# A change to a kernel

A Trainium2 kernel in Tile. Each change is traced through the code before it is run; then its result is given, and at the end why.

## The inputs

From the reference program:

~~~python
D_MODEL = 1024
BATCH = 1
SEQ = 1024
DEPTH = 1
GRID_W = 64
CTX_LEN = 256
N_BRANCH = 4
BRANCH_W = D_MODEL // 4
S5_GROUP = 16
S5_GROUPS = BRANCH_W // S5_GROUP
S5_STATE = 64
NA_HEAD_DIM = 64
NA_HEADS = BRANCH_W // NA_HEAD_DIM
NA_WIN_ROWS = 8
NA_WIN_COLS = 16
NA_SCALE = NA_HEAD_DIM ** -0.5
CONV_W = 3
CHUNK = 128
SGU_GROUPS = 4
SGU_GROUP_W = BRANCH_W // SGU_GROUPS
D_FF = 4 * D_MODEL
N_MOD = 6
EPS = 1e-6
NEG_INF = -1e30
N_SLOTS = 9
IN_W = N_SLOTS * BRANCH_W + N_BRANCH * D_MODEL
SPLIT_IDX = tuple(BRANCH_W * k for k in range(1, N_SLOTS + 1))
kernel_name = 'hybrid_diffusion_parallel_mixer'
_first_inputs = setup_inputs
_narrow_inputs = setup_inputs
~~~

The reference program's inputs, by name, type and shape:

~~~text
x: float32 [1, 1024, 1024]
c: float32 [1, 1024]
ctx: float32 [1, 256, 1024]
c_ctx: float32 [1024]
ada_w: float32 [1, 1024, 6144]
ada_b: float32 [1, 6144]
norm_g: float32 [1, 2, 1024]
final_g: float32 [1024]
w_in: float32 [1, 1024, 6400]
w_branch: float32 [1, 4, 256, 1024]
w_out: float32 [1, 1024, 1024]
s5_lam_re: float32 [1, 2, 16, 64]
s5_lam_im: float32 [1, 2, 16, 64]
s5_log_dt: float32 [1, 2, 16]
s5_b_re: float32 [1, 2, 16, 64, 16]
s5_b_im: float32 [1, 2, 16, 64, 16]
s5_c_re: float32 [1, 2, 16, 16, 64]
s5_c_im: float32 [1, 2, 16, 16, 64]
s5_d: float32 [1, 256]
s5_glu_w: float32 [1, 256, 256]
s5_glu_b: float32 [1, 256]
na_rpb: float32 [1, 4, 15, 31]
conv_w: float32 [1, 3, 256]
sgu_ln_g: float32 [1, 256]
sgu_ln_b: float32 [1, 256]
sgu_w: float32 [1, 4, 128, 128]
sgu_b: float32 [1, 4, 128]
w_ff1: float32 [1, 1024, 4096]
w_ff2: float32 [1, 4096, 1024]
~~~

## The kernel

This version passes the check below. Parts that the changes do not touch are left out, as marked.

~~~python
import math
from contextlib import ExitStack
import numpy as np
import concourse.bass as bass
import concourse.tile as tile
from concourse import mybir
from concourse.masks import make_identity
from concourse._compat import with_exitstack
F32 = mybir.dt.float32
F32R = mybir.dt.float32r
I32 = mybir.dt.int32
AF = mybir.ActivationFunctionType
# ... lines 13 to 17 left out
L = 1024
LC = 256
NK = 8
EPS = 1e-6
NEG = -1e30
MAGIC = 12582912.0
TWO_PI = 2.0 * math.pi
PI_LO = 3.1415925
def _parts(value, bits):
    out = []
    rest = value
    for b in bits:
        m, e = math.frexp(rest)
        p = math.ldexp(math.floor(m * (1 << b)), e - b)
        out.append(p)
        rest -= p
# ... lines 34 to 39 stand in the diff
LN2_PARTS = _parts(math.log(2.0), (11, 12))
@with_exitstack
def tile_backbone(ctx: ExitStack, tc: tile.TileContext, a: dict, out: bass.AP):
    nc = tc.nc
    V = nc.vector
    S = nc.scalar
    G = nc.gpsimd
    T = nc.tensor
    def pool(name, **kw):
        return tc.tile_pool(name=name, bufs=kw.pop("bufs", 1), **kw)
    def tt(o, x, y, op):
        V.tensor_tensor(out=o, in0=x, in1=y, op=op)
    def ts(o, x, s1, op0, s2=None, op1=None, eng=None):
        kw = {} if op1 is None else {"op1": op1}
        (eng or V).tensor_scalar(out=o, in0=x, scalar1=s1, scalar2=s2, op0=op0, **kw)
    def stt(o, x, s, y, op0, op1):
        V.scalar_tensor_tensor(out=o, in0=x, scalar=s, in1=y, op0=op0, op1=op1)
    def split(hi, lo, src):
        S.activation(hi, src, AF.Copy)
        tt(lo, src, hi.bitcast(F32), ALU.subtract)
    def mm3(acc, w, x, start, stop):
        T.matmul(acc, w[0], x[0], start=start, stop=False)
        T.matmul(acc, w[0], x[1], start=False, stop=False)
# ... lines 63 to 69 stand in the diff
    ones = const.tile([128, 128], F32, name="ones")
    V.memset(ones, 1.0)
    onec = ones[:, 0:1]
    sil = const.tile([128, NK, 2], F32, name="sil")
    ngt = const.tile([128, 2, NK], F32, name="ngt")
    fgt = const.tile([128, NK], F32, name="fgt")
    adab = const.tile([128, 6 * NK], F32, name="adab")
    mod0 = const.tile([128, 2, 2, NK], F32, name="mod0")
    modl = []
    for i in range(4):
        modl.append(const.tile([128, NK], F32, name=f"modl{i}"))
    ud = dram.tile([16, 16, 8, 160], F32, name="ud")
    yd = dram.tile([16, 16, 8, 128], F32, name="yd")
# ... lines 83 to 88 stand in the diff
        ts(y.bitcast(I32), y.bitcast(I32), -1, ALU.mult, 0x5F3759DF, ALU.add)
        yield
        for _ in range(3):
            tt(q, y, y, ALU.mult)
            yield
            stt(q, q, -0.5, v, ALU.mult, ALU.mult)
            yield
            stt(y, q, 1.5, y, ALU.add, ALU.mult)
            yield
    def rsqrt_table(y, v, q):
        V.reciprocal(y, v)
        S.activation(y, y, AF.Sqrt)
        tt(q, y, y, ALU.mult)
        stt(q, q, -0.5, v, ALU.mult, ALU.mult)
        stt(y, q, 1.5, y, ALU.add, ALU.mult)
    def rsqrt(y, v, q, beside=()):
        for _ in rsqrt_steps(y, v, q):
            next(beside, END) if beside else None
    def fexp(o, x, t1, t2, ti):
        ts(t1, x, 1.0 / math.log(2.0), ALU.mult, MAGIC, ALU.add)
        yield
        ts(t1, t1, -MAGIC, ALU.add)
        yield
        stt(t2, t1, -LN2_PARTS[0], x, ALU.mult, ALU.add)
        yield
        stt(t2, t1, -LN2_PARTS[1], t2, ALU.mult, ALU.add)
        yield
        stt(t2, t1, -LN2_PARTS[2], t2, ALU.mult, ALU.add)
        ts(t1, t1, -127.0, ALU.max, 127.0, ALU.min)
        yield
        ts(o, t2, 1.0 / 5040.0, ALU.mult, 1.0 / 720.0, ALU.add)
        ts(t1, t1, 127.0, ALU.add)
        yield
        V.tensor_copy(ti, t1)
        for n in (120.0, 24.0, 6.0, 2.0, 1.0, 1.0):
            tt(o, o, t2, ALU.mult)
            yield
            ts(o, o, 1.0 / n, ALU.add)
            if n == 120.0:
                ts(ti, ti, 23, ALU.logical_shift_left)
# ... lines 129 to 131 left out
    def together(*chains):
        chains = list(chains)
        while chains:
            chains = [c for c in chains if next(c, END) is not END]
    def load_chunk(src, dma=None):
        raw = wpool.tile([128, 1024], F32, tag="raw", name="raw")
        (dma or nc.sync).dma_start(raw, src)
        return raw
    def load_w(src, shape):
        raw = load_chunk(src)
        hi = wpool.tile([128, 1024], F32R, tag="whi", name="whi")
        lo = wpool.tile([128, 1024], F32R, tag="wlo", name="wlo")
        split(hi, lo, raw)
        pat = dict(k=shape)
        return (hi.rearrange("p (k c) -> p k c", **pat), lo.rearrange("p (k c) -> p k c", **pat))
    def w_in(chunk):
        return load_w(a["w_in"][chunk], 8)
    right = ExitStack()
    P_al = right.enter_context(pool("p_al", side="right"))
    P_y = right.enter_context(pool("p_y", bufs=2, side="right", reuse_waits="tile"))
    alh = P_al.tile([128, NK, L], F32R, name="alh")
    all_ = P_al.tile([128, NK, L], F32R, name="all")
    psS = ExitStack()
    pq = psS.enter_context(tc.tile_pool(name="psS", bufs=1, space=PSUM, reuse_waits="tile"))
# ... lines 156 to 159 left out
    def ps_mm():
        return pp.tile([128, 512], F32, tag="mm", name="mm")
    def ps_t():
        return pp.tile([128, 512], F32, tag="t", name="pt")
    def ps_s():
        return pp.tile([128, 1024], F32, tag="s", name="sc", bufs=1)
    P_r = ExitStack()
    acp = P_r.enter_context(pool("p_ac", side="right"))
    ach = acp.tile([128, NK, LC], F32R, name="ach")
    acl = acp.tile([128, NK, LC], F32R, name="acl")
    P_v = ExitStack()
    pv = P_v.enter_context(pool("p_v"))
    vtok = pv.tile([128, 10, 256], F32, name="vtok")
    kctx = [pv.tile([128, LC], F32R, name=f"kctx{h}") for h in range(4)]
# ... lines 174 to 194 stand in the diff
        q = st.tile([128, ntile], F32, name=f"{tagp}_q")
        ts(v, ss, 1.0 / D, ALU.mult, EPS, ALU.add)
        if table:
            rsqrt_table(y, v, q)
        else:
            rsqrt(y, v, q, beside)
        return y
    def diag(st, y, t, bufs=2):
        dg = st.tile([128, 128], F32, tag="dg", name="dg", bufs=bufs)
        ts(dg, ident, y[:, t : t + 1], ALU.mult)
        return dg
    def bcast_rows(st, y, n, ps):
        rb = ps()
        for t in range(n):
            T.matmul(rb[:, t * 128 : (t + 1) * 128], ones, diag(st, y, t), start=True, stop=True)
        return rb
    def s5_params(prm):
        names = "dt z0 z1 t1 t2 mg den cr ci a0 a1 b0 b1".split()
        q = {n: s5p.tile([128, 16], F32, name=f"s5_{n}") for n in names}
        ti = s5p.tile([128, 16], I32, name="s5_ti")
        yield from fexp(q["dt"], ld, q["t1"], q["t2"], ti)
# ... lines 216 to 219 left out
        def angle(i, t1, t2):
            ts(t1, q["z1"], 1.0 / TWO_PI, ALU.mult, 0.25 * i, ALU.add)
            yield
            ts(t1, t1, MAGIC, ALU.add)
            yield
            ts(t1, t1, -MAGIC, ALU.add)
            yield
            x = q["z1"]
            for p in PI_PARTS:
                stt(t2, t1, -p, x, ALU.mult, ALU.add)
                yield
                x = t2
            if i:
                ts(t2, t2, 0.5 * math.pi, ALU.add)
                yield
            ts(sc[:, i], t2, -PI_LO, ALU.max, PI_LO, ALU.min)
        def den():
# ... lines 237 to 241 left out
            V.reciprocal(q["den"], q["den"])
        r8 = s5p.tile([128, 16], F32, name="r8")
        def magnitude():
            yield from fexp(q["mg"], q["z0"], q["t1"], q["t2"], ti)
# ... lines 246 to 260 left out
        def powers():
# ... lines 262 to 266 left out
            for n in (1, 2, 4):
                br = pwr[:, n : n + 1].to_broadcast([128, n, 16]) if n > 1 else pwr[:, 1:2]
                bi = pwi[:, n : n + 1].to_broadcast([128, n, 16]) if n > 1 else pwi[:, 1:2]
                t0, t1 = ta[:, 0, :n], ta[:, 1, :n]
# ... lines 271 to 289 left out
        def phasors():
            steps = [(sc[:, 1], sc[:, 0])] + [(e1r[:, i], e1i[:, i]) for i in range(2)] + [(epr[:, i], epi[:, i]) for i in range(8)]
# ... lines 292 to 300 left out
        def scale():
            yield
            ts(q["dt"], pwr[:, 1], -1.0, ALU.add)
            tt(q["b0"], pwi[:, 1], li, ALU.mult)
            yield
            tt(q["cr"], q["dt"], lr, ALU.mult)
            tt(q["ci"], pwi[:, 1], lr, ALU.mult)
            yield
            tt(q["cr"], q["cr"], q["b0"], ALU.add)
            tt(q["dt"], q["dt"], li, ALU.mult)
            yield
            tt(q["cr"], q["cr"], q["den"], ALU.mult)
            tt(q["ci"], q["ci"], q["dt"], ALU.subtract)
            yield
            tt(q["ci"], q["ci"], q["den"], ALU.mult)
# ... lines 316 to 350 left out
    class Norm:
# ... lines 352 to 356 left out
        def square(self, k):
            sq = st.tile([128, 512], F32, tag="sqa" if k == 0 else "sq", name="sq", bufs=1 if k == 0 else 2)[:, : self.n]
            if self.eng is G:
                G.tensor_tensor(out=sq, in0=self.src(k), in1=self.src(k), op=ALU.mult)
            else:
                S.activation(sq, self.src(k), AF.Square)
            self.sqs.append(sq)
        def add(self, eng=None):
            (eng or self.eng).tensor_tensor(out=self.sqs[0], in0=self.sqs[0], in1=self.sqs.pop(1), op=ALU.add)
        def sums(self, ks=range(NK), eng=None):
# ... lines 367 to 370 left out
        def total(self):
            for i, v in enumerate(self.sqs):
                for t in range(self.ntile):
                    T.matmul(self.ss[:, t : t + 1], v[:, t * 128 : (t + 1) * 128], onec,
                             start=(i == 0 and t == 0), stop=(i == 1 and t == self.ntile - 1))
        def rstd(self, beside=()):
            self.y = finish_rstd(st, self.ss[:, : self.ntile], self.ntile, self.tagp, beside=beside)
        def diags(self):
            self.dgs = [diag(st, self.y, t, 4) for t in range(self.ntile)]
        def spread(self):
            self.rb = self.ps()[:, : self.n]
            for t, dg in enumerate(self.dgs):
                T.matmul(self.rb[:, t * 128 : (t + 1) * 128], ones, dg, start=True, stop=True)
# ... lines 384 to 386 left out
    def x_mod(nrm, c0, ks, between=None):
        def scale(k):
            stt(nrm.src(k), nrm.src(k), mod0[:, 0, 1, k : k + 1], nrm.rb, ALU.mult, ALU.mult)
        scale(ks[0])
        for i, k in enumerate(ks):
# ... lines 392 to 395 left out
            hi, lo = alh[:, k, c0 : c0 + 512], all_[:, k, c0 : c0 + 512]
# ... lines 397 to 399 left out
    def c_mod(ks):
        rb = n1.rb
        def scale(k):
            stt(xc(k), xc(k), mod0[:, 1, 1, k : k + 1], rb, ALU.mult, ALU.mult)
# ... lines 404 to 410 left out
    class ModGroup:
# ... lines 412 to 435 left out
        def flip(self):
# ... lines 437 to 439 left out
            ks = slice(2 * g, 2 * g + 2)
# ... lines 441 to 443 left out
    def proj(w, half, ps=ps_mm):
        acc = ps()
# ... lines 446 to 450 left out
        acc = ps_mm()
# ... lines 452 to 454 left out
    def k_stacks(acc, n, dst):
        for h in range(2):
            src = acc[64 * h : 64 * h + 64, :n]
            hi = dst(h)[64 * h : 64 * h + 64]
            lo = dst(h)[64 - 64 * h : 128 - 64 * h]
# ... lines 460 to 523 left out
        for nm, src in (("r", wr), ("i", wi)):
# ... lines 525 to 551 left out
        xs = []
# ... lines 553 to 579 left out
        V.tensor_tensor_scan(out=flat(xr), data0=flat(rt), data1=flat(pr_), initial=0.0, op0=ALU.mult, op1=ALU.add)
        V.tensor_tensor_scan(out=flat(xi), data0=flat(rt), data1=flat(pi_), initial=0.0, op0=ALU.mult, op1=ALU.add)
# ... lines 582 to 598 left out
        py = ps_t()
# ... lines 600 to 608 left out
    def token_major(slot, hi, lo):
        for b in range(2):
            raw = load_chunk(a["w_in"][2 * slot + b])
            cs = slice(b * 128, (b + 1) * 128)
            split(hi[:, :, cs], lo[:, :, cs], raw.rearrange("p (k c) -> p k c", k=8))
    def token_tiles(x, t0, n, hi, lo, emit, dst0):
        accs = [ps_mm() for _ in range(n // 2)]
        for k in range(NK):
            for t in range(n):
# ... lines 618 to 620 left out
                first, last = k == 0 and t % 2 == 0, k == NK - 1 and t % 2 == 1
# ... lines 622 to 624 left out
        for i, acc in enumerate(accs):
            emit(dst0 + 2 * i, acc)
    xl = (alh, all_)
# ... lines 628 to 636 left out
    def bank(tag):
# ... lines 638 to 643 left out
    def v_step(x, accs, t0, n, k):
        for t in range(n):
            o = accs[t // 2][:, (t % 2) * 256 : (t % 2) * 256 + 256]
            xs = slice((t0 + t) * 128, (t0 + t + 1) * 128)
            first, last = k == 0 and t % 2 == 0, k == NK - 1 and t % 2 == 1
# ... lines 649 to 653 left out
        xs = slice(512 * half, 512 * half + 512)
# ... lines 655 to 657 left out
    def split_w(raw, eng=G):
        hi = wpool.tile([128, 1024], F32R, tag="whi", name="whi")
        lo = wpool.tile([128, 1024], F32R, tag="wlo", name="wlo")
        S.activation(hi, raw, AF.Copy)
        eng.tensor_tensor(out=lo, in0=raw, in1=hi.bitcast(F32), op=ALU.subtract)
# ... lines 663 to 667 left out
        eng.tensor_tensor(out=vwl[:, :, cs], in0=raw.rearrange("p (k c) -> p k c", k=8), in1=vwh[:, :, cs].bitcast(F32), op=ALU.subtract)
    def warm(n):
        for _ in range(n):
            T.matmul(wb[:, :128], ones, ones, start=True, stop=True)
    def v(k):
        return lambda: v_step(xl, b_v, 4 * cur, 4, k)
# ... lines 674 to 695 left out
        for _ in range(7):
# ... lines 697 to 768 left out
        for _ in prm_steps:
# ... lines 770 to 783 left out
            kt = st.tile([128, LC], F32, tag="sq", name="kt", bufs=2)
# ... lines 785 to 789 left out
    pp = psA.enter_context(tc.tile_pool(name="psA", bufs=3, space=PSUM, reuse_waits="tile"))
    P_s5 = ExitStack()
    s5 = P_s5.enter_context(pool("p_s5", reuse_waits="tile"))
    P_r.close()
    P_cs = ExitStack()
    cs = P_cs.enter_context(pool("p_cs", side="right", reuse_waits="tile"))
    done = {}
    def sgu():
# ... lines 798 to 803 left out
        vs = cs.tile([128, 8, 256], F32, name="vs")
        st6 = cs.tile([128, 8, 6], F32, name="st6")
        mv = cs.tile([128, 8, 2], F32, name="mv")
        rs = cs.tile([128, 8], F32, name="sgrs")
# ... lines 808 to 817 left out
        for t0 in (0, 4):
# ... lines 819 to 880 left out
    def s5_tail(s5):
# ... lines 882 to 902 left out
        nxt = load_y(0, 0)
        yield
        yield
        for blk in range(2):
            for half in range(2):
                y, u = nxt
                if (blk, half) != (1, 1):
                    nxt = load_y(blk + half, 1 - half)
# ... lines 911 to 936 left out
    def attention(at):
# ... lines 938 to 942 left out
        for pair in range(2):
            ks = [at.tile([128, L], F32R, tag=f"ks{h}", name=f"ks{h}") for h in range(2)]
# ... lines 945 to 962 left out
            for half in range(2):
                acc = proj(w, half)
                xs = slice(half * 512, half * 512 + 512)
                for h in range(2):
                    src = acc[64 * h : 64 * h + 64, :]
                    for d in range(2):
                        ds = slice(64 * d, 64 * d + 64)
# ... lines 970 to 979 left out
            def scores(i):
# ... lines 981 to 985 left out
                for h in range(2):
# ... lines 987 to 1001 left out
                    V.tensor_tensor_reduce(
                        out=e[:, 256 : 256 + nb], in0=sc[:, 256 : 256 + nb],
                        in1=bt[h][:, bias0 : bias0 + nr].rearrange("p s c -> p (s c)"),
                        scale=1.0, scalar=m[:, 0:1], op0=ALU.add, op1=ALU.max, accum_out=m[:, 1:2])
# ... lines 1006 to 1048 left out
            for i in range(8):
                nxt = scores(i + 1) if i < 7 else None
# ... lines 1051 to 1056 left out
    def side():
# ... lines 1058 to 1061 left out
        with pool("p_st", reuse_waits="tile") as st5:
            yield from s5_tail(st5)
        with pool("p_att", reuse_waits="tile") as at:
            yield from attention(at)
        P_v.close()
    def wb_load(gp, br, dq):
        hi = gp.tile([128, 2, 256], F32R, tag=f"gwh{br % 2}", name=f"gwh{br}")
        lo = gp.tile([128, 2, 256], F32R, tag=f"gwl{br % 2}", name=f"gwl{br}")
        raw = wpool.tile([128, 1024], F32, tag="raw", name="raw")
# ... lines 1071 to 1074 left out
    def gates(gp, branches, first, last):
        wyc = {}
        late = None
        def merge(br, y, d, half, sg, pm, new, end):
            ds = slice(d % 2 * 128, d % 2 * 128 + 128)
# ... lines 1080 to 1093 left out
        for d in range(NK):
# ... lines 1095 to 1097 left out
            for bi, (br, y) in enumerate(branches):
                w = w_in(18 + 8 * br + d)
                for half in range(2):
# ... lines 1101 to 1107 left out
                    late = (br, y, d, half, sg, pm, first and bi == 0, bi == len(branches) - 1)
# ... lines 1109 to 1118 left out
    def mods(gp):
        def load(mi, qr, i):
            raw = gp.tile([128, 2, 256], F32, tag="mraw", name="mraw", bufs=2)
            G.dma_start(raw, a["ada2"][mi, i * 256 : (i + 1) * 256, qr * 256 : (qr + 1) * 256].rearrange("(k p) c -> p k c", p=128))
            return raw
        todo = [(mi, qr, i) for mi in range(4) for qr in range(4) for i in range(4)]
        nxt = load(*todo[0])
        for n, (mi, qr, i) in enumerate(todo):
            raw = nxt
            if n + 1 < len(todo):
                nxt = load(*todo[n + 1])
            if i == 0:
                macc = gp.tile([128, 256], F32, tag="macc", name="mlacc", bufs=1)
                ts(macc, raw[:, 0], sil[:, 0, 0:1], ALU.mult)
            else:
                stt(macc, raw[:, 0], sil[:, 2 * i, 0:1], macc, ALU.mult, ALU.add)
            stt(macc, raw[:, 1], sil[:, 2 * i + 1, 0:1], macc, ALU.mult, ALU.add)
            yield
            if i < 3:
                continue
            pc = ps_t()
            for q in range(2):
                T.matmul(pc[:, q : q + 1], macc[:, q * 128 : (q + 1) * 128], onec, start=True, stop=True)
            c0 = 2 * qr
            tt(modl[mi][:, c0 : c0 + 2], pc[:, :2], adab[:, 16 + 8 * mi + c0 : 18 + 8 * mi + c0], ALU.add)
            if mi == 2 and qr == 3:
                stt(modl[2], modl[2], 1.0, ngt[:, 1], ALU.add, ALU.mult)
    chain = side()
    def weave(main, *others):
        left = [0.0] * len(others)
        for _ in main:
            for i, (gen, rate) in enumerate(others):
                left[i] += rate
                while left[i] >= 1.0:
                    left[i] -= 1.0
                    next(gen, END)
    weave(conv(), (chain, R_CONV))
    weave(sgu(), (chain, R_CONV))
    P_cs.close()
    with pool("p_g1", side="right", reuse_waits="tile") as gp:
        mod_steps = mods(gp)
        weave(gates(gp, ((2, done["conv"]), (3, done["sgu"])), True, None), (chain, R_G1), (mod_steps, R_MODS))
        y0 = late_y(gp, 0)
        weave(gates(gp, ((0, y0),), False, None), (chain, R_G1), (mod_steps, R_MODS))
        for gen in (chain, mod_steps):
            for _ in gen:
                pass
    P_m = ExitStack()
    mp = P_m.enter_context(pool("p_m", reuse_waits="tile"))
    mh = mp.tile([128, NK, L], F32R, name="mh")
    ml = mp.tile([128, NK, L], F32R, name="ml")
    with pool("p_g2", side="right", reuse_waits="tile") as gp:
        y1 = late_y(gp, 1)
        for _ in gates(gp, ((1, y1),), False, (mh, ml)):
# ... lines 1173 to 1307 stand in the diff
    def cols(v, k):
        return c(f(v).reshape(k, 128).T)
    w_in = f(inp["w_in"])[0]
    rpb = f(inp["na_rpb"])[0]
    pad = np.zeros((4, 15, 127), np.float32)
    pad[:, :, 48:79] = rpb
    toep = np.stack([pad[:, :, 63 - q : 127 - q] for q in range(64)], axis=1)
    rpbt = np.concatenate([toep[:, :, 1:15], toep[:, :, 0:14]], axis=1).reshape(4, 128, 14, 64)
    amask = np.zeros((128, 64), np.float32)
    for q in range(64):
        s = min(max(q - 8, 0), 48)
        m = np.full(64, NEG, np.float32)
# ... lines 1320 to 1322 left out
    ada = f(inp["ada_w"])[0]
    def dp(v):
        return c(np.moveaxis(f(v)[0], 1, 2).reshape((128, 16) + f(v).shape[4:]))
    d = {
        "xT": c(f(inp["x"])[0].T),
        "ctxT": c(f(inp["ctx"])[0].T),
        "cc": c(np.stack([cols(f(inp["c"])[0], 8), cols(inp["c_ctx"], 8)], axis=-1)),
        "ada01": c(ada[:, :2048].reshape(8, 128, 2, 4, 2, 128).transpose(3, 1, 0, 2, 4, 5).reshape(4, 128, 8, 512)),
        "ada2": c(np.moveaxis(ada[:, 2048:].reshape(1024, 4, 1024), 1, 0)),
        "adab": cols(f(inp["ada_b"])[0], 48),
        "ng": c(np.stack([cols(f(inp["norm_g"])[0, i], 8) for i in range(2)], axis=1)),
        "fg": cols(inp["final_g"], 8),
        "w_in": c(w_in.reshape(8, 128, 50, 128).transpose(2, 1, 0, 3).reshape(50, 128, 1024)),
# ... lines 1336 to 1342 stand in the diff
        "s5br": c(f(inp["s5_b_re"])[0].transpose(0, 2, 1, 3).reshape(128, 16, 16)),
        "s5bi": c(f(inp["s5_b_im"])[0].transpose(0, 2, 1, 3).reshape(128, 16, 16)),
        "s5cr": c(f(inp["s5_c_re"])[0].transpose(0, 3, 1, 2).reshape(128, 16, 16)),
        "s5ci": c(f(inp["s5_c_im"])[0].transpose(0, 3, 1, 2).reshape(128, 16, 16)),
        "s5d": cols(f(inp["s5_d"])[0], 2),
        "gluw": c(f(inp["s5_glu_w"])[0].reshape(2, 128, 256).transpose(1, 0, 2)),
        "glub": cols(f(inp["s5_glu_b"])[0], 2),
        "rpbt": c(rpbt),
        "amask": amask,
        "cw": c(f(inp["conv_w"])[0].reshape(3, 2, 128).transpose(2, 1, 0)),
        "lng": c(np.broadcast_to(f(inp["sgu_ln_g"])[0], (128, 256))),
        "lnb": c(np.broadcast_to(f(inp["sgu_ln_b"])[0], (128, 256))),
        "sguw": c(f(inp["sgu_w"])[0].transpose(2, 0, 1)),
        "sgub": c(np.repeat(f(inp["sgu_b"])[0].reshape(2, 2, 128), 64, axis=1).transpose(1, 0, 2)),
    }
    return d
def kernel(**inputs):
# ... lines 1360 to 1366 left out
    out = nc.dram_tensor("out_0", (D, L), F32, kind="ExternalOutput").ap()
# ... lines 1368 to 1370 left out
    return np.ascontiguousarray(r.results[0]["out_0"].T)[None]
~~~

## The check

Each version is built for the chip and then run in the instruction-level simulator with its race detector on. The run must end, and the outputs must be finite and agree with the reference within bounds. A version can fail by a data race, a semaphore race, a deadlock, NaN or inf, wrong values, a read of memory that it has not written, or a refusal by the build. The simulator fills memory that was never written with NaN and refuses most reads of bytes that still belong to an earlier tile. Tile gives a tile its slot at its first write; tiles of one tag take their slots in the order in which the code first writes them, while other ready work may be reordered; a deadlock over slots is found when the kernel is built.

## Change 1, to the kernel above

~~~diff
--- before.py
+++ after.py
@@ -34,6 +34,7 @@
     out.append(float(np.float32(rest)))
     return out
 PI_PARTS = _parts(TWO_PI, (9, 11, 11))
+PRO = 10
 R_CONV = 2
 R_G1 = 2.1
 R_MODS = 1.35
@@ -63,7 +64,8 @@
         T.matmul(acc, w[1], x[0], start=False, stop=stop)
     END = object()
     const = ctx.enter_context(pool("const"))
-    wpool = ctx.enter_context(pool("wpool", bufs=2))
+    P_w = ExitStack()
+    wpool = P_w.enter_context(pool("wpool", bufs=2, reuse_waits="tile"))
     dram = ctx.enter_context(tc.tile_pool(name="dscr", bufs=1, space=DRAM))
     ident = const.tile([128, 128], F32, name="ident")
     make_identity(nc, ident)
@@ -83,6 +85,9 @@
     kd = dram.tile([4, 128, 240], F32, name="kd")
     pmd = dram.tile([8, 128, 1024], F32, name="pmd")
     ysd = dram.tile([2, 128, 2, 1024], F32, name="ysd")
+    hld = dram.tile([128, NK, L], F32, name="hld")
+    m1d = dram.tile([PRO, 128, 512], F32, name="m1d")
+    hopd = [dram.tile([16, 128, 512], F32, name=f"hop{j}") for j in range(7)]
     def rsqrt_steps(y, v, q):
         ts(y.bitcast(I32), v.bitcast(I32), 1, ALU.logical_shift_right)
         yield
@@ -174,21 +179,20 @@
     P_prm = ExitStack()
     s5p = P_prm.enter_context(pool("p_prm"))
     run = {}
-    def sum_sq(sp, ss, x, k, n, eng):
-        nt = n // 128
+    def sum_sq(sp, x, k, eng, tag="sq", bufs=3, key="second"):
+        sq = sp.tile([128, 512], F32, tag=tag, name="sq", bufs=bufs)
+        S.activation(sq, x, AF.Square)
         if k == 0:
-            run["sq"] = sp.tile([128, 512], F32, tag="sqa", name="sqa", bufs=1)
-            S.activation(run["sq"][:, :n], x, AF.Square)
-            return
-        sq = sp.tile([128, 512], F32, tag="sq", name="sq", bufs=2)
-        S.activation(sq[:, :n], x, AF.Square)
-        if k < NK - 1:
-            eng.tensor_tensor(out=run["sq"][:, :n], in0=run["sq"][:, :n], in1=sq[:, :n], op=ALU.add)
-            return
-        for i, v in enumerate((run["sq"], sq)):
-            for t in range(nt):
+            run[key] = [sq]
+        elif k < NK - 1:
+            eng.tensor_tensor(out=run[key][0], in0=run[key][0], in1=sq, op=ALU.add)
+        else:
+            run[key].append(sq)
+    def sq_total(ss, key="second"):
+        for i, v in enumerate(run[key]):
+            for t in range(4):
                 T.matmul(ss[:, t : t + 1], v[:, t * 128 : (t + 1) * 128], onec,
-                         start=(i == 0 and t == 0), stop=(i == 1 and t == nt - 1))
+                         start=(i == 0 and t == 0), stop=(i == 1 and t == 3))
     def finish_rstd(st, ss, ntile, tagp, table=False, beside=()):
         v = st.tile([128, ntile], F32, name=f"{tagp}_v")
         y = st.tile([128, ntile], F32, name=f"{tagp}_y")
@@ -1173,135 +1177,491 @@
             pass
     right.close()
     psA.close()
+    tc_order = ExitStack()
+    tc_order.enter_context(tc.manual_schedule())
     right = ExitStack()
     P_hl = right.enter_context(pool("p_hl", side="right", reuse_waits="tile"))
-    hl = P_hl.tile([128, NK, L], F32, name="hl")
-    blh = P_hl.tile([128, NK, L], F32R, name="blh")
-    bll = P_hl.tile([128, NK, L], F32R, name="bll")
+    box = {"hl": P_hl.tile([128, NK, L], F32, tag="hl", name="hl")}
+    P_xa = right.enter_context(pool("p_xa", side="right", reuse_waits="tile"))
+    def x_op(pool_, j):
+        return [pool_.tile([128, 4, 512], F32R, tag=f"x{p}{j}", name=f"x{p}{j}") for p in "hl"]
+    xo = [x_op(P_xa, 0), x_op(P_xa, 1)]
+    fp = right.enter_context(pool("p_f1", side="right", reuse_waits="tile"))
     psB = ExitStack()
     pp = psB.enter_context(tc.tile_pool(name="psB", bufs=6, space=PSUM, reuse_waits="tile"))
+    T1s, T2s = slice(0, 512), slice(512, 1024)
     def ps_n():
         return pp.tile([128, 512], F32, tag="n", name="pn", bufs=2)
-    def second_norm(dp, ss, half):
-        xs = slice(half * 512, half * 512 + 512)
-        y = finish_rstd(dp, ss[:, :4], 4, f"rd{half}")
+    steps = []
+    todo = {}
+    WHERE = {0: (0, 0), 1: (0, 1), 2: (0, 0), 3: (1, 0), 4: "s3", 5: (0, 1), 6: (1, 1)}
+    READS = {4: ((0, 0), (1, 0)), 3: ((1, 0), (1, 1)), 2: ((0, 0), (1, 0)), 5: ((0, 0), (0, 1))}
+    def defer(n, f):
+        todo.setdefault(n, []).append(f)
+    def visits(us, js, sums=()):
+        vs = [dict(u=u, js=tuple(js), first=len(steps), pro=u < PRO, q={}, last={}) for u in us]
+        for j in js:
+            for v in vs:
+                if j != 4:
+                    v["last"][WHERE[j]] = len(steps) - 2
+                steps.append((v, j))
+        for v, at in zip(vs, sums):
+            for what, n in zip((4, 3, 2, 5), at):
+                if what in js or what in (2, 3):
+                    defer(v["first"] + n, lambda v=v, what=what: weight_sum(v, what))
+                    for qr in READS[what]:
+                        v["last"][qr] = max(v["last"].get(qr, 0), v["first"] + n)
+        return vs
+    everyone = []
+    for u in range(0, PRO, 2):
+        everyone += visits((u, u + 1), (0, 1))
+    for u in range(PRO):
+        everyone += visits((u,), (2, 3, 4, 5, 6), ((-5, -4, -3, -2),))
+    for u in range(PRO, 16):
+        everyone += visits((u,), range(7), ((-3, -2, -1, 0),))
+    for u in range(16, 28, 2):
+        everyone += visits((u, u + 1), range(7), ((-3, -2, -1, 2), (-1, 0, 1, 3)))
+    for u in (28, 30):
+        everyone += visits((u, u + 1), (0, 1, 2, 4, 6), ((-3, -2, -1, 0), (-1, 0, 1, 0)))
+    for u in (28, 30):
+        everyone += visits((u, u + 1), (3, 5), ((0, -3, -2, -1), (0, -2, -1, 0)))
+    def t_(tag, bufs, name=None, where=None):
+        return (where or fp).tile([128, 512], F32, tag=tag, name=name or tag, bufs=bufs)
+    fetches = {}
+    for qr in ((0, 0), (0, 1), (1, 0), (1, 1)):
+        users = [v for v in everyone if qr in v["last"]]
+        for i, v in enumerate(users):
+            n = v["first"] - 9
+            if i >= 3:
+                n = max(n, users[i - 3]["last"][qr])
+            fetches.setdefault(n, []).append((v, qr))
+    def fetch(n):
+        for v, (c, k) in fetches.pop(n, ()):
+            u = v["u"]
+            src = a["w_ff1"][2 * u + c] if u < 16 else a["w_ff2"][u - 16, c]
+            q = v["q"][c, k] = t_(f"q{c}{k}", 3, where=hp if c else fp)
+            nc.sync.dma_start(q, src[:, 512 * k : 512 * k + 512])
+    def weight_sum(v, what):
+        q = v["q"]
+        def add(o, x, y, op=ALU.subtract):
+            G.tensor_tensor(out=o, in0=x, in1=y, op=op)
+        if what == 4:
+            q["s3"] = t_("s3", 2, where=hp)
+            add(q["s3"], q[0, 0], q[1, 0])
+        elif what == 3:
+            add(q[1, 0], q[1, 0], q[1, 1], ALU.add)
+        elif what == 2:
+            add(q[0, 0], q[1, 0], q[0, 0])
+        else:
+            add(q[0, 1], q[0, 1], q[0, 0])
+    aops = {}
+    def prep(n):
+        v, j = steps[n]
+        hi = fp.tile([128, 512], F32R, tag="ah", name="ah", bufs=3)
+        lo = fp.tile([128, 512], F32R, tag="al", name="al", bufs=3)
+        split(hi, lo, v["q"][WHERE[j]])
+        aops[n] = (hi, lo)
+    live = {}
+    def product(n):
+        v, j = steps[n]
+        c = live.setdefault(v["u"], {})
+        name = "Z" if j == 1 or (v["pro"] and j == 0) else "Y" if j in (3, 5) else "X"
+        first = j in (0, 3) or (j == 1 and not v["pro"]) or (j == 2 and v["pro"])
+        if first:
+            c[name] = ps_mm()
+        bank = c[name]
+        hi, lo = aops.pop(n)
+        xh, xl = xo[j]
+        for k in range(4):
+            ks = slice(k * 128, k * 128 + 128)
+            T.matmul(bank, hi[:, ks], xh[:, k], start=first and k == 0, stop=False, skip_group_check=True)
+            T.matmul(bank, hi[:, ks], xl[:, k], start=False, stop=False, skip_group_check=True)
+            T.matmul(bank, lo[:, ks], xh[:, k], start=False, stop=k == 3, skip_group_check=True)
+    P_d = ExitStack()
+    dp = P_d.enter_context(pool("p_d", reuse_waits="tile"))
+    def second_scale(v, k, rb):
+        stt(v, v, modl[2][:, k : k + 1], rb, ALU.mult, ALU.mult)
+    def second_hi(v, k, x):
+        S.activation(x[0][:, k % 4], v, AF.Identity, bias=modl[1][:, k : k + 1])
+    def second_lo(v, k, x):
+        stt(x[1][:, k % 4], v, modl[1][:, k : k + 1], x[0][:, k % 4].bitcast(F32), ALU.add, ALU.subtract)
+    def first_half():
+        hl = box["hl"]
+        sq_total(box["ss"])
+        yield
+        y = finish_rstd(dp, box["ss"][:, :4], 4, "rd0")
         yield
         rb = bcast_rows(dp, y, 4, ps_n)
         yield
         for k in range(NK):
-            t1 = dp.tile([128, 512], F32, tag="t1", name="t1", bufs=2)
-            b = modl[1][:, k : k + 1]
-            hi = blh[:, k, xs]
-            stt(t1, hl[:, k, xs], modl[2][:, k : k + 1], rb, ALU.mult, ALU.mult)
-            S.activation(hi, t1, AF.Identity, bias=b)
-            stt(bll[:, k, xs], t1, b, hi.bitcast(F32), ALU.add, ALU.subtract)
-            yield
-    P_d = ExitStack()
-    dp = P_d.enter_context(pool("p_d", side="right", reuse_waits="tile"))
-    norm2 = []
-    for half in range(2):
-        xs = slice(half * 512, half * 512 + 512)
-        ss = ps_n()
-        for d in range(NK):
-            w = load_w(a["w_out"][d], 8)
-            acc = ps_mm()
-            for k in range(NK):
-                mm3(acc, (w[0][:, k], w[1][:, k]), (mh[:, k, xs], ml[:, k, xs]), k == 0, k == NK - 1)
-            xin = dp.tile([128, 512], F32, tag="xin", name="xin", bufs=2)
-            G.dma_start(xin, a["xT"][d * 128 : (d + 1) * 128, xs])
-            stt(hl[:, d, xs], acc, modl[0][:, d : d + 1], xin, ALU.mult, ALU.add)
-            sum_sq(dp, ss, hl[:, d, xs], d, 512, G)
-            for g in norm2:
-                next(g, END)
-                next(g, END)
-        norm2 = [second_norm(dp, ss, half)]
+            v = hl[:, k, T1s]
+            second_scale(v, k, rb)
+            second_hi(v, k, xo[k // 4])
+            if k:
+                second_lo(hl[:, k - 1, T1s], k - 1, xo[(k - 1) // 4])
+            yield
+        second_lo(hl[:, 7, T1s], 7, xo[1])
+        yield
+    outs = [(half, d) for half in range(2) for d in range(NK)]
+    w_raw = {}
+    w_split = {}
+    accs = {}
+    def w_load(i):
+        w_raw[i] = load_chunk(a["w_out"][outs[i][1]])
+    def w_prep(i):
+        hi = wpool.tile([128, 1024], F32R, tag="whi", name="whi")
+        lo = wpool.tile([128, 1024], F32R, tag="wlo", name="wlo")
+        split(hi, lo, w_raw.pop(i))
+        w_split[i] = tuple(w.rearrange("p (k c) -> p k c", k=8) for w in (hi, lo))
+    def out_evac(i):
+        half, d = outs[i]
+        xs = T2s if half else T1s
+        h = box["hl"][:, d, xs]
+        stt(h, accs.pop(i), modl[0][:, d : d + 1], xins.pop(i), ALU.mult, ALU.add)
+        nc.sync.dma_start(hld[:, d, xs], h)
+        sum_sq(dp, h, d, G)
+    xins = {}
+    def x_load(i):
+        half, d = outs[i]
+        xins[i] = dp.tile([128, 512], F32, tag="xin", name="xin", bufs=3)
+        nc.sync.dma_start(xins[i], a["xT"][d * 128 : (d + 1) * 128, T2s if half else T1s])
+    norm = None
+    w_load(0)
+    w_load(1)
+    w_prep(0)
+    x_load(0)
+    for i, (half, d) in enumerate(outs):
+        xs = T2s if half else T1s
+        acc = accs[i] = ps_mm()
+        w = w_split.pop(i)
+        for k in range(NK):
+            mm3(acc, (w[0][:, k], w[1][:, k]), (mh[:, k, xs], ml[:, k, xs]), k == 0, k == NK - 1)
+        if i:
+            out_evac(i - 1)
+        if i + 1 < len(outs):
+            x_load(i + 1)
+            w_prep(i + 1)
+        if i + 2 < len(outs):
+            w_load(i + 2)
+        if i == NK:
+            box["ss"] = ps_n()
+            norm = first_half()
+        if norm:
+            next(norm, END)
+            next(norm, END)
+        if i == len(outs) - 4:
+            for n in sorted(n for n in fetches if n < -2):
+                fetch(n)
+        if i == len(outs) - 1:
+            for _ in norm:
+                pass
+            for n in range(2):
+                prep(n)
+                fetch(n - 2)
+    out_evac(len(outs) - 1)
+    product(0)
+    box["ss"] = ps_n()
+    sq_total(box["ss"])
+    P_d.close()
     P_m.close()
-    NB = 16
-    with pool("p_f", reuse_waits="tile") as fp:
-        def ff1(w1, half, more=()):
-            xs = slice(half * 512, half * 512 + 512)
-            hh = fp.tile([128, 2, 512], F32R, tag=f"hh{half}", name=f"hh{half}", bufs=2)
-            hlw = fp.tile([128, 2, 512], F32R, tag=f"hlw{half}", name=f"hlw{half}", bufs=2)
-            for c in range(2):
-                acc = ps_mm()
-                w = w1[c]
-                for k in range(NK):
-                    mm3(acc, (w[0][:, k], w[1][:, k]), (blh[:, k, xs], bll[:, k, xs]), k == 0, k == NK - 1)
-                r = fp.tile([128, 512], F32, tag="r", name="r", bufs=3)
-                S.activation(r, acc, AF.Relu)
-                S.activation(r, r, AF.Square)
-                split(hh[:, c], hlw[:, c], r)
-                if more:
-                    next(more, END)
-                    next(more, END)
-            return hh, hlw
-        def ff2_weights(b):
-            w2 = []
-            for c in range(2):
-                raw = load_chunk(a["w_ff2"][2 * b + c])
-                hi = fp.tile([128, 1024], F32R, tag="w2h", name="w2h", bufs=3)
-                lo = fp.tile([128, 1024], F32R, tag="w2l", name="w2l", bufs=3)
-                split(hi, lo, raw)
-                w2.append((hi, lo))
-            return w2
-        def ff2(w2, h1, t0, n):
-            xs, hs = slice(t0, t0 + n), slice(t0 % 512, t0 % 512 + n)
+    P_w.close()
+    P_xb = ExitStack()
+    xbp = P_xb.enter_context(pool("p_xb", reuse_waits="tile"))
+    hp = P_xb.enter_context(pool("p_f2", reuse_waits="tile"))
+    xo += [x_op(xbp, j) for j in range(2, 7)]
+    def hid():
+        return t_("t", 6, where=hp)
+    def mtile():
+        return t_("m", 4)
+    def operand_hi(j, k, src):
+        S.activation(xo[j][0][:, k], src, AF.Copy)
+    def operand_lo(j, k, src, eng=None):
+        xh, xl = xo[j]
+        (eng or V).tensor_tensor(out=xl[:, k], in0=src, in1=xh[:, k].bitcast(F32), op=ALU.subtract)
+    def second_half():
+        hl = box["hl"]
+        y = finish_rstd(hp, box["ss"][:, :4], 4, "rd1")
+        dgs = hid()
+        for t in range(4):
+            ts(dgs[:, t * 128 : (t + 1) * 128], ident, y[:, t : t + 1], ALU.mult)
+        bd = hp.tile([128, 4], F32, name="bd")
+        tt(bd, modl[1][:, 4:8], modl[1][:, 0:4], ALU.subtract)
+        yield
+        rb = ps_n()
+        for t in range(4):
+            T.matmul(rb[:, t * 128 : (t + 1) * 128], ones, dgs[:, t * 128 : (t + 1) * 128], start=True, stop=True)
+        yield
+        t1 = {}
+        def v(k, half):
+            return hl[:, k, T2s if half else T1s]
+        def b2(k):
+            return modl[1][:, k + 4 : k + 5]
+        def late(k):
+            t2 = hid()
+            stt(t2, v(k + 4, 1), b2(k), t1[k], ALU.add, ALU.subtract)
+            operand_hi(2, k, t2)
+            operand_hi(3, k, t1[k])
+            operand_lo(3, k, t1[k], G)
+            t1[k] = t2
+        for k in range(4):
+            second_scale(v(k, 1), k, rb)
+            second_scale(v(k + 4, 1), k + 4, rb)
+            t1[k] = hid()
+            G.tensor_tensor(out=t1[k], in0=v(k, 1), in1=v(k, 0), op=ALU.subtract)
+            second_hi(v(k + 4, 1), k + 4, xo[5])
+            yield
+            if k:
+                operand_lo(2, k - 1, t1[k - 1])
+            second_lo(v(k + 4, 1), k + 4, xo[5])
+            late(k)
+            yield
+            if k:
+                stt(t1[k - 1], v(k + 3, 0), b2(k - 1), t1[k - 1], ALU.add, ALU.subtract)
+                operand_hi(6, k - 1, t1[k - 1])
+                operand_lo(6, k - 1, t1[k - 1], G)
+        operand_lo(2, 3, t1[3])
+        yield
+        stt(t1[3], v(7, 0), b2(3), t1[3], ALU.add, ALU.subtract)
+        operand_hi(6, 3, t1[3])
+        operand_lo(6, 3, t1[3], G)
+        t3 = {}
+        for k in range(4):
+            t3[k] = hid()
+            stt(t3[k], v(k + 4, 1), bd[:, k : k + 1], v(k, 1), ALU.add, ALU.subtract)
+            operand_hi(4, k, t3[k])
+            if k:
+                operand_lo(4, k - 1, t3[k - 1])
+            yield
+        operand_lo(4, 3, t3[3])
+        yield
+    def square(o, x):
+        S.activation(o, x, AF.Relu)
+        S.activation(o, o, AF.Square)
+    def square_v(x):
+        stt(x, x, 0.0, x, ALU.max, ALU.mult)
+    def save(j, u, x):
+        nc.sync.dma_start(hopd[j][u], x)
+    def padd(o, x, y, op=ALU.add):
+        G.tensor_tensor(out=o, in0=x, in1=y, op=op)
+    def after1(n, u, j, c, pro):
+        if j == 0:
+            c["m1"] = mtile()
+            S.activation(c["m1"], c["Z" if pro else "X"], AF.Copy)
+            if pro:
+                nc.sync.dma_start(m1d[u], c["m1"])
+        elif j == 1:
+            h = c["h11"] = hid()
+            if pro:
+                square(h, c["Z"])
+            else:
+                tt(h, c["Z"], c["m1"], ALU.add)
+                square_v(h)
+            save(0, u, h)
+        elif j in (2, 4):
+            m = c["u2" if j == 2 else "u3"] = mtile()
+            if pro:
+                tt(m, c["X"], c["m1"], ALU.add)
+            else:
+                S.activation(m, c["X"], AF.Copy)
+            if j == 4:
+                c["h22"] = hid()
+                defer(n, lambda: padd(c["h22"], m, c["m5"]))
+                defer(n + 1, lambda: (square(c["h22"], c["h22"]), save(5, u, c["h22"])))
+        elif j == 3:
+            c["m5"] = mtile()
+            S.activation(c["m5"], c["Y"], AF.Copy)
+            if pro:
+                c["h11"] = hid()
+                nc.sync.dma_start(c["h11"], hopd[0][u])
+        elif j == 5:
+            h = c["h12"] = hid()
+            tt(h, c["Y"], c["u2"], ALU.add)
+            if pro:
+                square(h, h)
+            else:
+                square_v(h)
+            def t3():
+                t = hid()
+                padd(t, c["h22"], h, ALU.subtract)
+                save(4, u, t)
+            def t1():
+                padd(h, h, c["h11"], ALU.subtract)
+                save(3, u, h)
+            def t2():
+                tt(c["h22"], c["h22"], h, ALU.subtract)
+                save(2, u, c["h22"])
+            def t4():
+                tt(c["h21"], c["h21"], c["h22"], ALU.subtract)
+                save(6, u, c["h21"])
+            for k, f in enumerate((t3, t1, t2, t4)):
+                defer(n + 1 + k, f)
+        else:
+            h = c["h21"] = hid()
+            if pro:
+                tt(h, c["X"], c["m1"], ALU.add)
+                square(h, h)
+            else:
+                square(h, c["X"])
+            save(1, u, h)
+    def after2(n, u, j, c):
+        d = 2 * (u % 4)
+        s1, s2 = modl[3][:, d : d + 1], modl[3][:, d + 1 : d + 2]
+        o11, o12, o21, o22 = (box["hl"][:, e, xs] for e in (d, d + 1) for xs in (T1s, T2s))
+        def part(bank, s, o, eng=None):
+            m = mtile()
+            S.activation(m, bank, AF.Copy, scale=s)
+            if eng:
+                eng.tensor_tensor(out=o, in0=o, in1=m, op=ALU.add)
+            else:
+                defer(n + 1, lambda: padd(o, o, m))
+        def whole(bank, s, o):
+            stt(o, bank, s, o, ALU.mult, ALU.add)
+        last = u >= 28
+        if j == 0:
+            part(c["X"], s1, o11)
+        elif j == 1:
+            whole(c["Z"], s1, o11)
+            if last:
+                defer(n + 2, lambda: norm_part(n + 2, d, 0))
+        elif j == 2:
+            part(c["X"], s1, o12)
+        elif j == 3:
+            part(c["Y"], s2, o22, V if last else None)
+            if last:
+                norm_part(n, d + 1, 1)
+        elif j == 4:
+            part(c["X"], s2, o22)
+        elif j == 5:
+            whole(c["Y"], s1, o12)
+            if last:
+                norm_part(n, d, 1)
+        else:
+            whole(c["X"], s2, o21)
+            if last:
+                norm_part(n, d + 1, 0)
+    done_parts = [0, 0]
+    def norm_part(n, d, half):
+        v = box["hl"][:, d, T2s if half else T1s]
+        sum_sq(hp, v, done_parts[half], V, "t", 6, f"end{half}")
+        S.activation(v, v, AF.Copy, scale=fgt[:, d : d + 1])
+        done_parts[half] += 1
+        if done_parts[half] == NK:
+            last_norm(n, half)
+    def last_norm(n, half):
+        xs = T2s if half else T1s
+        ov = out.rearrange("(k p) t -> p k t", p=128)
+        c = {}
+        def total():
+            c["ss"] = ps_n()
+            sq_total(c["ss"], f"end{half}")
+        def rstd():
+            c["y"] = finish_rstd(hp, c["ss"][:, :4], 4, f"rf{half}", True)
+            c["dg"] = hid()
+            for t in range(4):
+                ts(c["dg"][:, t * 128 : (t + 1) * 128], ident, c["y"][:, t : t + 1], ALU.mult)
+        def spread():
+            c["rb"] = ps_n()
+            for t in range(4):
+                sl = slice(t * 128, (t + 1) * 128)
+                T.matmul(c["rb"][:, sl], ones, c["dg"][:, sl], start=True, stop=True)
+            c["rs"] = hid()
+            S.activation(c["rs"], c["rb"], AF.Copy)
+        def scale(d, eng, queue):
+            v = box["hl"][:, d : d + 2, xs]
+            src = c["rs"] if eng is G else c["rb"]
+            eng.tensor_tensor(out=v, in0=v, in1=src.unsqueeze(1).to_broadcast([128, 2, 512]), op=ALU.mult)
+            queue.dma_start(ov[:, d : d + 2, xs], v)
+        if half:
+            total()
+            rstd()
+            spread()
+            for d, eng, queue in ((0, V, nc.sync), (2, G, nc.scalar), (4, V, nc.sync), (6, V, nc.sync)):
+                scale(d, eng, queue)
+        else:
+            defer(n + 1, total)
+            defer(n + 2, rstd)
+            defer(n + 3, spread)
+            for k in range(4):
+                defer(n + 4 + k // 2, lambda k=k: scale(2 * k, (G, V)[k % 2], nc.sync))
+    fresh = {j: (-1, 4) for j in range(7)}
+    def refill_task(j, q, kb):
+        raw = xo[j][1][:, q].bitcast(F32)
+        def load():
+            nc.sync.dma_start(raw, hopd[j][4 * kb + q])
+        def hi():
+            operand_hi(j, q, raw)
+        def lo():
+            operand_lo(j, q, raw)
+        return load, hi, lo, j, kb
+    second = second_half()
+    one = fp.tile([128, 1], F32, name="one")
+    queue = []
+    waiting = []
+    pace = 0.0
+    N = len(steps)
+    for n in range(N + 1):
+        if n < N:
+            v, j = steps[n]
+            u = v["u"]
+            if n:
+                assert fresh[j] == (u // 4 - 4 if u >= 16 else -1, 4), (n, u, j, fresh)
+                product(n)
+        if n:
+            w, i = steps[n - 1]
+            e = w["u"]
+            if e < 16:
+                after1(n, e, i, live[e], w["pro"])
+            else:
+                after2(n, e, i, live[e])
+            if e in (15, 17 + 2, 23, 27):
+                kb = (e - 15) // 4
+                queue += [refill_task(i, q, kb) for q in range(4)]
+                if kb == 3:
+                    queue.sort(key=lambda x: x[3] in (3, 5))
+        if n < 2 * PRO:
+            if n:
+                next(second, END)
+            if n > 3:
+                next(second, END)
+        elif n == 2 * PRO:
+            for _ in second:
+                pass
+            box["hl"] = P_hl.tile([128, NK, L], F32, tag="hl", name="hl")
             for d in range(NK):
-                ds = slice(d * 128, d * 128 + 128)
-                acc = ps_mm()[:, :n]
-                for c in range(2):
-                    mm3(acc, (w2[c][0][:, ds], w2[c][1][:, ds]), (h1[0][:, c, hs], h1[1][:, c, hs]), c == 0, c == 1)
-                stt(hl[:, d, xs], acc, modl[3][:, d : d + 1], hl[:, d, xs], ALU.mult, ALU.add)
-                yield d
-        def last_norm(w2, h1, t0, n, end):
-            xs = slice(t0, t0 + n)
-            nt = n // 128
-            ss = ps_n()
-            for d in ff2(w2, h1, t0, n):
-                v = hl[:, d, xs]
-                sum_sq(fp, ss, v, d, n, V)
-                S.activation(v, v, AF.Copy, scale=fgt[:, d : d + 1])
-            y = finish_rstd(fp, ss[:, :nt], nt, f"rf{t0}", True)
-            rb = bcast_rows(fp, y, nt, ps_n)[:, :n]
-            rs = fp.tile([128, 512], F32, tag="r", name="rs", bufs=3)[:, :n]
-            S.activation(rs, rb, AF.Copy)
-            ov = out.rearrange("(k p) t -> p k t", p=128)
-            for i, d in enumerate(range(0, NK, 2)):
-                v = hl[:, d : d + 2, xs]
-                if end and i != 1:
-                    tt(v, v, rb.unsqueeze(1).to_broadcast([128, 2, n]), ALU.mult)
-                else:
-                    G.tensor_tensor(out=v, in0=v, in1=rs.unsqueeze(1).to_broadcast([128, 2, n]), op=ALU.mult)
-                (nc.scalar if end and i == 1 else nc.sync).dma_start(ov[:, d : d + 2, xs], v)
-        one = fp.tile([128, 1], F32, name="one")
-        S.activation(one, onec, AF.Sqrt)
-        for b in range(NB):
-            w1 = [load_w(a["w_ff1"][2 * b + c], 8) for c in range(2)]
-            if b == 0:
-                more = norm2[0]
-                h0 = ff1(w1, 0, more)
-                w2 = ff2_weights(b)
-                for _ in ff2(w2, h0, 0, 512):
-                    next(more, END)
-                P_d.close()
-                for _ in ff2(w2, ff1(w1, 1), 512, 512):
-                    pass
-                continue
-            h0 = ff1(w1, 0)
-            if b < NB - 1:
-                h1 = ff1(w1, 1)
-                w2 = ff2_weights(b)
-                for half, h in ((0, h0), (1, h1)):
-                    for _ in ff2(w2, h, half * 512, 512):
-                        pass
-            else:
-                w2 = ff2_weights(b)
-                last_norm(w2, h0, 0, 512, False)
-                h1 = ff1(w1, 1)
-                last_norm(w2, h1, 512, 256, False)
-                last_norm(w2, h1, 768, 256, True)
+                nc.sync.dma_start(box["hl"][:, d], hld[:, d])
+            S.activation(one, onec, AF.Sqrt)
+        if n < N and 2 * PRO - 2 <= n:
+            if n + 1 < N and steps[n + 1][0]["pro"] and steps[n + 1][1] == 2:
+                x = steps[n + 1][0]["u"]
+                live[x]["m1"] = mtile()
+                nc.sync.dma_start(live[x]["m1"], m1d[x])
+        if n + 2 < N:
+            prep(n + 2)
+        for f in todo.pop(n, ()):
+            f()
+        while n in todo:
+            for f in todo.pop(n):
+                f()
+        fetch(n)
+        if queue or waiting:
+            pace += 2
+            while pace >= 1.0:
+                pace -= 1.0
+                x = waiting.pop(0) if len(waiting) > 3 or (waiting and not queue) else None
+                if queue:
+                    waiting.append(queue.pop(0))
+                    waiting[-1][0]()
+                if x:
+                    x[1]()
+                    x[2]()
+                    fresh[x[3]] = (x[4], fresh[x[3]][1] + 1 if fresh[x[3]][0] == x[4] else 1)
+    for n in sorted(todo):
+        for f in todo[n]:
+            f()
+    tc_order.close()
     right.close()
     psB.close()
+    P_xb.close()
 def _layout(inp):
     f = np.asarray
     c = np.ascontiguousarray
@@ -1336,7 +1696,7 @@
         "wbr": c(f(inp["w_branch"])[0].reshape(4, 2, 128, 4, 256).transpose(0, 3, 2, 1, 4).reshape(16, 128, 512)),
         "w_out": c(f(inp["w_out"])[0].reshape(8, 128, 8, 128).transpose(2, 1, 0, 3).reshape(8, 128, 1024)),
         "w_ff1": c(f(inp["w_ff1"])[0].reshape(8, 128, 32, 128).transpose(2, 1, 0, 3).reshape(32, 128, 1024)),
-        "w_ff2": c(f(inp["w_ff2"])[0].reshape(32, 128, 1024)),
+        "w_ff2": c(f(inp["w_ff2"])[0].reshape(4, 4, 2, 128, 4, 2, 128).transpose(0, 4, 5, 3, 2, 1, 6).reshape(16, 2, 128, 1024)),
         "s5lr": dp(inp["s5_lam_re"]),
         "s5li": dp(inp["s5_lam_im"]),
         "s5ld": c(np.broadcast_to(f(inp["s5_log_dt"])[0][:, None, :], (2, 64, 16)).reshape(128, 16)),
~~~

### Trace

1. Hunks.
- Constant `PRO = 10`.
- `wpool` moves to the closable `P_w`.
- New DRAM tiles `hld`, `m1d`, `hopd[0..6]`.
- `sum_sq` keeps its running sum in the same tag as the squares (`bufs=3`); the matmuls move to `sq_total`.
- Tail under `manual_schedule`: pools `p_hl`, `p_xa`, `p_f1`, `p_d`, `p_xb`, `p_f2`; PSUM tags `mm` (6) and `n` (2); both FF layers become seven-product 2×2 block multiplies over 224 steps.
- `w_ff2` is relaid to `[16, 2, 128, 1024]`.

2. Step numbers. Visits occupy 0–19 (pairs, j 0,1), 20–69, 70–111, 112–195, 196–215 (j 0,1,2,4,6) and 216–223 (j 3,5). The lowest `todo` key is 20−5 = 15, so none is skipped.

3. Is `hp` used before it exists? Fetches with n < 0 come only from visits with j 0,1, so `c` = 0 and `hp if c else fp` picks `fp`. The first `c` = 1 fetch is at 20−9 = 11, inside the main loop.

4. Weight algebra. `weight_sum` in order 4,3,2,5 gives S3 = A11−A21, S1 = A21+A22, S2 = S1−A11, S4 = A12−S2. Does an in-place sum land on the wrong side of a `prep`? Within a step `prep(n + 2)` precedes `todo`. Offsets from `first`:
- u 0–9, second visit: S2 at −3, prep of j2 at −2; S4 at −2, prep j5 at +1.
- u 10–15: prep j0 at −2, S2 at −1, prep j2 at 0; prep j1 at −1, S4 at 0.
- Pairs, second member: prep j0 at −1, S2 at 1, prep j2 at 3; prep j1 at 1, S4 at 3.
- j 3,5 visits refetch the quarters. First member: S1 −3, prep −2, S4 −1, prep 0. Second member: one later throughout.
Each read sees the intended version.

5. Quarter slots (`bufs` 3). User i is fetched no earlier than `users[i - 3]["last"]`, and `fetch(n)` follows `prep` and `todo`. Is a fetch then too late? Tightest cases for `q11`: u=29's last visit is fetched at 212 and read at 214; u=30's at 213, read at 217; a pair's second member at first−4, read at first. For the pairs u 16–27, `s3` (2 slots) is read by first+7 and rewritten at first+11.

6. Activation operands. `t1 = v(k,1) − v(k,0)` is T1, the bias cancelling. `late` forms T2 = B22−T1. `xo[6]` is `v(k + 3, 0) + b2(k - 1) − t1[k - 1]` = B21−T2, written after `operand_lo(2, k - 1, ...)` has read T2. `bd` supplies the bias difference for T3. `first_half` has 12 yields and is drained before `product(0)`; `second_half` has 16 and is drained at n = 20, after that step's `product`. Does `product(20)` miss `xo[2]`? The `next` calls run one each at n = 1–3 and two each from n = 4, so the generator ends at n = 10.

7. PSUM accumulation. X takes j0, j2, j4, j6; Y takes j3, j5; Z takes j1; for `pro` units j0 goes to Z instead of X. `start=first and k == 0` is set once per tile. The Trainium skill, "PSUM — Partial Sum Buffer", states that the last-matmul flag has no effect on the written bits, that, transposes of 1- or 2-byte elements aside, only a first matmul in the same bank clears them, and that a synchronised mid-group read is allowed. Each tile fills a whole bank, so no other group clears it. Step n−1 is evacuated after `product(n)`; could that product already add to the same bank? Sequences alternate X,Z,X,Y,X,Y,X, or X,Y,X,Y,X, or interleave two units, so never. At most X, Y, Z of two units are live: 6. Tag `n` holds ss and rb in turn, two at most.

8. `after1`. h11 = M1+M2, u2 = M1+M6, u3 = u2+M7, h22 = u3+M5, h12 = u2+M5+M3, h21 = u3−M4. For `pro` units Z accumulates M1+M2, and `m1` is reloaded from `m1d[x]` at first−1 (n = 19 ≥ 18) and added to each X read. With n5 the step handling j5: h22 is squared at n5, `t3` runs at n5+1, h21 is written at n5+1, `t4` at n5+4. Slots of `t` (6): h11, h22, h12, h21, t3 make five at the peak. Slots of `m` (4): m1, u2, m5, u3 at first+3; at first+4 `tt(h, c["Y"], c["u2"], ...)` frees u2 before the next `m1` load. Exactly enough.

9. `w_ff2` layout. Row = 1024·kb+256·q+128·half+p, which is chunk 2(4kb+q)+half, matching `hopd[j][4 * kb + q]` and `w_ff1[2 * u + c]`. Output chunk is `2 * (u % 4) + c`. `after2` adds o11 M1, M2; o12 U2, M5+M3; o22 M5, U3; o21 U3−M4. All four blocks are complete.

10. Refill pacing. With s = 105 (u=15), four tasks are queued per step from s+1 and two handled per step; j is finished at s+4+2j and needed at s+7+2j. For e = 27, j6 is queued at 196, finished at 199, needed at 204. The `assert fresh[j]` holds. Each load is traced after the last product of the old contents, and the last `hopd` save (u=15) is at step 115, long before kb = 3.

11. `hl`. `dma_start(hld[:, d, xs], h)` is traced before the in-place `second_scale`. The new `hl` tile is written at n = 20, after the old one's last reader, and first read at 113. `norm_part` for (d,0) follows the deferred `padd` and `whole`; (d+1,1) follows j4's add and the VectorE add. Half 0 completes at 216, with defers through 221; half 1 completes at 224.

12. `sq` in `p_d`. The k=0 tile is held and k=1..7 use the other two slots. `sq_total` is traced at i = 8, before `out_evac(8)` replaces `run["second"]`. `raw` and `whi` (2 slots) each have two live tiles.

13. Engine legality. GpSimd touches only SBUF tiles: `padd` uses `t`, `m` and `hl`, `scale` picks `rs`. Each VectorE op has at most one PSUM input. DMAs are F32 to F32, the refill through `.bitcast(F32)`, so nothing casts on the sync queue.

14. SBUF bytes per partition, FF phase: hl 32768, `p_xa` 32768, `p_f1` 16×2048+32 = 32800, `p_xb` 81920, `p_f2` 14×2048+320 = 28992, printed `const` 1632. Total 210880, against about 208 KiB = 212992 usable per the Trainium skill, "SBUF — State Buffer". The output-projection phase needs about 199 KiB. The closing of `P_s5` and `P_prm` lies in lines left out.

15. Weighing. No printed line yields a fault: slots, banks, algebra and space all close. The riskiest new access is the refill DMA into `xo[j][1]` followed by the in-place `operand_lo`; it is closed by queuing only after step `(e, i)` has been traced and by `assert fresh[j] == ...`. The thin margins are 2 KiB of SBUF and the full `m` tag. The version is expected to pass.

Verdict before the run: it passes the check (chance of passing: 72 in 100).

### Result

The version passed the check. It also gave the right result on a Trainium2 chip.

## Why change 1 passed

A near version deadlocked:

~~~text
DeadlockException: Deadlock detected!
Tile t_11178 (needed by I-11179, InstTensorTensor from kernel.py::52) is waiting for a slot of tag 't' (without tag= or offset=, a tile's tag is its name) of pool 'p_f2' (bufs=6); all of that tag's slots are held by t_11078, t_11097, t_11121, t_11154, t_11156, t_11170.
If the tiles on a line above must be live at the same time, raise bufs= for their tag or give some of them another tag.
  line 1719, in kernel: with tile.TileContext(nc) as tc:
~~~

From that version to this one (the hunks that bear on the fault; 10 others are left out):

~~~diff
--- before.py
+++ after.py
@@ -1475,11 +1489,9 @@
                 save(3, u, h)
             def t2():
-                c["t2"] = hid()
-                tt(c["t2"], c["h22"], h, ALU.subtract)
-                save(2, u, c["t2"])
+                tt(c["h22"], c["h22"], h, ALU.subtract)
+                save(2, u, c["h22"])
             def t4():
-                t = hid()
-                tt(t, c["h21"], c["t2"], ALU.subtract)
-                save(6, u, t)
+                tt(c["h21"], c["h21"], c["h22"], ALU.subtract)
+                save(6, u, c["h21"])
             for k, f in enumerate((t3, t1, t2, t4)):
                 defer(n + 1 + k, f)
@@ -1572,20 +1584,16 @@
             for k in range(4):
                 defer(n + 4 + k // 2, lambda k=k: scale(2 * k, (G, V)[k % 2], nc.sync))
-    refills = []
+    fresh = {j: (-1, 4) for j in range(7)}
     def refill_task(j, q, kb):
-        c = {}
+        raw = xo[j][1][:, q].bitcast(F32)
         def load():
-            c["t"] = hid()
-            nc.sync.dma_start(c["t"], hopd[j][4 * kb + q])
+            nc.sync.dma_start(raw, hopd[j][4 * kb + q])
         def hi():
-            if q == 0:
-                xo[j] = x_op(P_xa if j < 2 else xbp, j)
-            operand_hi(j, q, c["t"])
+            operand_hi(j, q, raw)
         def lo():
-            operand_lo(j, q, c["t"])
-        return load, hi, lo
+            operand_lo(j, q, raw)
+        return load, hi, lo, j, kb
     second = second_half()
     one = fp.tile([128, 1], F32, name="one")
-    fetched = 2
     queue = []
     waiting = []
@@ -1636,15 +1643,17 @@
             for f in todo.pop(n):
                 f()
+        fetch(n)
         if queue or waiting:
-            pace += 1.5 if n > 150 else 2
+            pace += 2
             while pace >= 1.0:
                 pace -= 1.0
-                if queue and len(waiting) < 4:
+                x = waiting.pop(0) if len(waiting) > 3 or (waiting and not queue) else None
+                if queue:
                     waiting.append(queue.pop(0))
                     waiting[-1][0]()
-                if len(waiting) > 2 or (waiting and not queue):
-                    x = waiting.pop(0)
+                if x:
                     x[1]()
                     x[2]()
+                    fresh[x[3]] = (x[4], fresh[x[3]][1] + 1 if fresh[x[3]][0] == x[4] else 1)
     for n in sorted(todo):
         for f in todo[n]:
~~~

The deciding place is tag `t` of `p_f2` (`t_("t", 6, where=hp)`) where, in the near version, the last FF1 units overlap the first refill. The rule comes from the message: a seventh tile cannot get a slot while all six holders still have readers waiting behind it, and the build finds this, so no program results.

The waiting instruction is the `tt` helper. The message names no roles, but the count fits step 107 of the near version. Likely holders: h22, h12, h21 of u=14 (steps 103–105), two refill tiles from `c["t"] = hid()` at step 106 (t_11154, t_11156), and h11 of u=15. Then `c["t2"] = hid()` asks for a seventh. h22 and h12 are read by that very `tt`, h21 by `t4`, h11 at step 113, and the refill tiles by an `operand_lo` traced later on VectorE.

This version loads refills straight into the operand, `raw = xo[j][1][:, q].bitcast(F32)`, taking no `t` slot, and `t2`, `t4` work in place: `tt(c["h22"], c["h22"], h, ALU.subtract)`. Step 107 holds four tiles; step 112 peaks at five. The in-place `t2` removes the tile that waited, and the refill line removes two of the holders; neither was run alone. With only `t2`, `t4` in place, step 112 would still count h11, h22, h12, h21, two refills and t3, seven. But `t3` runs on GpSimd and the refills' readers on ScalarE and VectorE, so that count alone does not show a deadlock.

The trace in hindsight. One number was false, without effect: step 11 has the new `hl` first read at 113, but `part` defers its `padd` to `n + 1`, so the first read is at 114. Step 8 decided it: "h11, h22, h12, h21, t3 make five at the peak" recounts correctly against six slots. It did not note that five holds only because refills take no `t` tile; step 15 named the refill DMA as riskiest for ordering, not for slots. Step 8 also left `t` uncounted in `second_half` and `last_norm`; the pass covers those. Step 14's 210880 bytes recomputes, but rested on left-out lines for closing `P_s5` and `P_prm`. The result settles that doubt, the 2 KiB margin and the full `m` tag.

To carry over. In a hand-ordered Tile pipeline where deferred work and prefetches draw on one tag, count that tag's live tiles step by step at the phase boundaries, prefetched tiles still waiting for their reader included, and compare with `bufs`.
